# A change to a kernel

A Trainium2 kernel in raw Bass. Each change is traced through the code before it is run; then its result is given, and at the end why.

## The inputs

From the reference program:

~~~python
D_MODEL = 1024
BATCH = 1
SEQ = 1024
DEPTH = 1
CHUNK = 64
HEAD_DIM = 64
EPS = 1e-6
NEG_INF = -1e30
GDN_HEADS = D_MODEL // (2 * HEAD_DIM)
GDN_WIDTH = GDN_HEADS * HEAD_DIM
GDN_CONV = 4
SWA_Q_HEADS = D_MODEL // (2 * HEAD_DIM)
SWA_KV_HEADS = SWA_Q_HEADS // 4
SWA_WIDTH = SWA_Q_HEADS * HEAD_DIM
SWA_KV_WIDTH = SWA_KV_HEADS * HEAD_DIM
SWA_WINDOW = 128
SWA_WIN_CHUNKS = -(-SWA_WINDOW // CHUNK)
REL_BUCKETS = 32
REL_MAX_DIST = 128
MIX_WIDTH = GDN_WIDTH + SWA_WIDTH
IN_SIZES = (GDN_WIDTH, GDN_WIDTH, GDN_WIDTH, GDN_WIDTH, GDN_HEADS, GDN_HEADS, SWA_WIDTH, SWA_KV_WIDTH, SWA_KV_WIDTH)
IN_WIDTH = 4 * GDN_WIDTH + 2 * GDN_HEADS + SWA_WIDTH + 2 * SWA_KV_WIDTH
PEER_HEADS = 8
PEER_NKEYS = 128
PEER_EXPERTS = PEER_NKEYS * PEER_NKEYS
PEER_TOPK = 16
PEER_KEY_HALF = 128
PEER_BLOCK = 128
PLE_DIM = 256
kernel_name = 'hybrid_gdn_swa_peer_block'
_drawn_inputs = setup_inputs
def setup_inputs(seed: int = 0) -> dict:
    key = jax.random.key(seed)
    ks = jax.random.split(key, 21)
    f32 = jnp.float32
    L = DEPTH
    def nrm(k, shape, scale):
        return jax.random.normal(k, shape, f32) * scale
    def gain(k, shape):
        return 1.0 + 0.05 * jax.random.normal(k, shape, f32)
    return {
        'x': nrm(ks[0], (BATCH, SEQ, D_MODEL), 1.0),
        'p': nrm(ks[1], (DEPTH, BATCH, SEQ, PLE_DIM), 1.0),
        'g_mix': gain(ks[2], (L, D_MODEL)),
        'w_in': nrm(ks[3], (L, D_MODEL, IN_WIDTH), D_MODEL ** -0.5),
        'gdn_conv_w': nrm(ks[4], (L, GDN_CONV, 3 * GDN_WIDTH), GDN_CONV ** -0.5),
        'gdn_a_log': jnp.log(jax.random.uniform(ks[5], (L, GDN_HEADS), f32, 1.0, 16.0)),
        'gdn_dt_bias': jnp.log(jnp.expm1(jax.random.uniform(ks[6], (L, GDN_HEADS), f32, 1e-3, 0.1))),
        'gdn_norm_g': gain(ks[7], (L, HEAD_DIM)),
        'swa_q_norm_g': gain(ks[8], (L, HEAD_DIM)),
        'swa_k_norm_g': gain(ks[9], (L, HEAD_DIM)),
        'swa_sinks': nrm(ks[10], (L, SWA_Q_HEADS), 0.5),
        'rel_bias': nrm(ks[11], (REL_BUCKETS, SWA_Q_HEADS), 0.1),
        'w_out': nrm(ks[12], (L, MIX_WIDTH, D_MODEL), MIX_WIDTH ** -0.5),
        'g_ffn': gain(ks[13], (L, D_MODEL)),
        'peer_w_query': nrm(ks[14], (L, D_MODEL, PEER_HEADS * 2 * PEER_KEY_HALF), D_MODEL ** -0.5),
        'peer_sub_keys': nrm(ks[15], (L, 2, PEER_HEADS, PEER_NKEYS, PEER_KEY_HALF), PEER_KEY_HALF ** -0.5),
        'peer_u': nrm(ks[16], (L, PEER_EXPERTS, D_MODEL), D_MODEL ** -0.5),
        'peer_v': nrm(ks[17], (L, PEER_EXPERTS, D_MODEL), 0.3),
        'g_ple': gain(ks[18], (L, D_MODEL)),
        'ple_w_gate': nrm(ks[19], (L, D_MODEL, D_MODEL), D_MODEL ** -0.5),
        'ple_w_proj': nrm(ks[20], (L, PLE_DIM, D_MODEL), PLE_DIM ** -0.5),
    }
def setup_inputs(seed=0):
    import zlib
    import numpy as np
    out = dict(_drawn_inputs(seed))
    spreads = {}
    factors = {'swa_q_norm_g': 5.724,
     'swa_k_norm_g': 5.395,
     'swa_sinks': 8.0,
     'rel_bias': 3.615,
     'g_ple': 6.711}
    for name, (base, spread) in spreads.items():
        noise = np.random.default_rng([zlib.crc32(name.encode()), seed]).standard_normal(out[name].shape)
        drawn = base * np.exp(spread * noise) if base else spread * noise
        out[name] = __import__('jax').numpy.asarray(drawn.astype(out[name].dtype))
    for name, factor in factors.items():
        out[name] = (out[name] * factor).astype(out[name].dtype)
    return out
~~~

## The kernel

This version passes the check below. Parts that the changes do not touch are left out, as marked.

~~~python
from contextlib import ExitStack
import numpy as np
import concourse.bass as bass
from concourse import mybir
ALU = mybir.AluOpType
ACT = mybir.ActivationFunctionType
AX = mybir.AxisListType
F32 = mybir.dt.float32
U32 = mybir.dt.uint32
P = 128
D = 1024
DC = D // P
SEQ = 1024
NT = SEQ // P
# ... lines 15 to 20 left out
TOKW = 2832 - QKV
# ... lines 22 to 28 left out
RELS = 320
PLE = 256
PH = 8
NKEYS = 128
TOPK = 16
NHH = 2 * PH
SLOTS = PH * TOPK
G = 8
NG = SLOTS // G
QCOL = 256
NQ = PH * 2 * 128 // QCOL
# ... lines 40 to 51 stand in the diff
    n = np.abs(rel)
    large = exact + (np.log(np.maximum(n, 1) / exact) / np.log(REL_MAX_DIST / exact) * (half - exact)).astype(np.int32)
    return (rel > 0).astype(np.int32) * half + np.where(n < exact, n, np.minimum(large, half - 1)).astype(np.int32)
def constants():
    c = np.zeros((P, C_ALL), np.float32)
    i = np.arange(P)
    row, col = i[:, None], i[None, :]
# ... lines 59 to 65 left out
    for l in range(LEVELS):
        at = C_LEVEL + l * P
        c[:, at:at + P] = (row >> (l + 1) == col >> (l + 1)) & ((col >> l) & 1 == 1) & ((row >> l) & 1 == 0)
    w = np.arange(WIN)[None, :]
    seen = np.where(row < CHUNK, w < 2 * CHUNK, w >= CHUNK)
# ... lines 71 to 76 stand in the diff
                 swa_sinks, rel_bias, w_out, g_ffn, peer_w_query, peer_sub_keys, peer_u, peer_v, g_ple, ple_w_gate,
# ... lines 78 to 80 left out
    sub_keys, table_u, table_v = peer_sub_keys[0], peer_u[0], peer_v[0]
# ... lines 82 to 86 left out
    with ExitStack() as ctx:
        def signal(name):
            return ctx.enter_context(nc.semaphore(name))
# ... lines 90 to 123 left out
        c_pT_ready = signal("c_pT_ready")
# ... lines 125 to 138 stand in the diff
        v_landed = [signal(f"v_landed{u}") for u in range(G)]
        weights_ready = signal("weights_ready")
        diag_ready = signal("diag_ready")
# ... lines 142 to 145 left out
        vector_front = signal("vector_front")
# ... lines 147 to 197 left out
        scores_ready = signal("scores_ready")
# ... lines 199 to 219 left out
        xb_ready = signal("xb_ready")
        vector_step = signal("vector_step")
        wait_carrier = signal("wait_carrier")
        def sb(where, name, shape, dt=F32):
            return where.enter_context(nc.sbuf_tensor(name, shape, dt))
        bank = [ctx.enter_context(nc.psum_tensor(f"bank{i}", [P, 512], F32)) for i in range(6)]
        acc = ctx.enter_context(nc.psum_tensor("expert_sum", [P, D], F32))
        cst = sb(ctx, "constants", [P, C_ALL])
        ident = cst[:, C_ID:C_ID + P]
# ... lines 229 to 240 left out
        with ExitStack() as a_ctx:
# ... lines 242 to 249 left out
            a_cv = [sb(a_ctx, f"conv_sum{u}", [P, SEQ]) for u in range(2)]
# ... lines 251 to 275 stand in the diff
            vcur = sb(b_ctx, "values_here", [P, P])
        def part(kb, cols):
            return arena[:, int(kb * KB):int(kb * KB) + cols]
# ... lines 279 to 287 left out
        amT = part(37.25, 8 * P).rearrange("p (s n) -> p s n", n=P)
# ... lines 289 to 295 stand in the diff
        nwT, u_sb, v_new, o_inter = knT, part(27.25, GW), part(29.25, GW), part(0, GW)
# ... lines 297 to 302 left out
        h1 = part(11.25, D)
        n2T = part(15.25, D).rearrange("p (c n) -> p c n", n=P)
        h_junk = part(0, D)
        qr = [part(19.25 + u, QCOL) for u in range(2)]
# ... lines 307 to 313 stand in the diff
        ctop = part(7, SLOTS).rearrange("p (h k) -> p h k", k=TOPK)
        cidx = part(7.5, SLOTS).rearrange("p (h k) -> p h k", k=TOPK).bitcast(U32)
        chalf = part(8, SLOTS).rearrange("p (h k) -> p h k", k=TOPK).bitcast(U32)
        chalf_f = part(8.5, 2 * SLOTS).rearrange("p (f s) -> p f s", f=2)
        e_half = part(9.5, 2 * SLOTS).rearrange("p (f s) -> p f s", f=2)
# ... lines 319 to 360 left out
        def _(sp):
# ... lines 362 to 364 left out
            with nc.allow_non_contiguous_dma("vectors of parameters, a few KB, loaded once"):
                sp.dma_start(g_mix_c[:], g_mix[0].rearrange("(c p) -> p c", p=P)).then_inc(g_mix_loaded, 16)
                w_in_v = w_in.rearrange("(c p) n -> p c n", p=P)
                for n in range(3):
                    cols = slice(n * 512, min(n * 512 + 512, TOKW))
# ... lines 370 to 413 left out
            sp.dma_start(bias_t[:], bass.AP(tensor=rel_dram.tensor, offset=WIN - 1 - CHUNK,
                                            ap=[[RELS - 1, P], [P * RELS, NH], [1, WIN]])).then_inc(bias_loaded, 16)
# ... lines 416 to 419 left out
            def experts_store(t):
                sp.wait_ge(h2_ready, (t + 1) * 2)
                sp.dma_start(h2_dram[bass.ds(t * P, P), :], h2_sb[:]).then_inc(h2_stored, 16)
            def front_loads(t):
                at = bass.ds(t * P, P)
                sp.wait_ge(vector_front, t)
                sp.sem_inc(wait_carrier)
                sp.dma_start(qkv_in, conv_dram.rearrange("(c p) n -> p c n", p=P)[:, :, at]).then_inc(qkv_loaded, 16)
                sp.dma_start(tokp, tok_dram[at, :]).then_inc(tok_loaded, 16)
                for i in range(NQ):
# ... lines 430 to 434 left out
                    if i >= 2:
                        sp.wait_ge(query_mm, t * NQ + i - 1)
# ... lines 437 to 444 left out
            sp.wait_ge(vector_front, NT)
            sp.wait_ge(h2_stored, 16 * (NT - 2))
            sp.dma_start(g_ple_b, g_ple.broadcast_to([P, D])).then_inc(c_gain_loaded, 16)
# ... lines 448 to 458 left out
            for u in range(2):
# ... lines 460 to 504 stand in the diff
                return nc.scalar.activation(out_, in_, func, **kw)
# ... lines 506 to 510 left out
            def token_out(t, u, more=True):
                act.wait_ge(a_nT_ready, (t + u + 1) * 2)
                nc.scalar.copy(a_nT[:, :, bass.ds((t + u) * P, P)], a_nTt[u][:]).then_inc(a_nT_copied, 1)
                for n, width in enumerate((512, 512, TOKW - 1024)):
# ... lines 515 to 517 left out
                    nc.scalar.copy(a_tok[u][:, n * 512:n * 512 + width], bank[2 + n][:, 0:width]).then_inc(a_tok_ready, 1)
# ... lines 519 to 530 left out
            def channel_pair(ct):
                for u in range(2):
                    for half in range(2):
                        act.wait_ge(a_channels_mm, (ct + u) * 2 + half + 1)
                        nc.scalar.copy(a_in[u][:, CONV - 1 + half * 512:CONV - 1 + half * 512 + 512],
                                            bank[2 * u + half][:, :]).then_inc(a_in_ready, 1)
# ... lines 537 to 540 left out
            for b in range(4):
                act.wait_ge(keys_T, b + 1)
                half, h0 = b // 2, (b % 2) * 4
                nc.scalar.copy(keysT[:].rearrange("p (h f) n -> p f h n", f=2)[:, half, h0:h0 + 4, :],
                               bank[4 + b % 2][:, :].rearrange("p (h n) -> p h n", n=P)).then_inc(keysT_ready, 1)
            for h in range(NH):
                act.wait_ge(rel_mm, h + 1)
                nc.scalar.copy(rel_rows[:, h, :], bank[4 + h % 2][:, 0:RELS]).then_inc(rel_rows_ready, 1)
# ... lines 549 to 606 left out
            def piece8(t):
# ... lines 608 to 620 left out
                nc.scalar.copy(mixT[:, 0:4, :].rearrange("p s n -> p (s n)"), bank[0][:, :]).then_inc(mix_ready, 1)
# ... lines 622 to 632 left out
            def piece11(t):
                act.wait_ge(av_mm, t + 1)
                nc.scalar.copy(mixT[:, 4:8, :].rearrange("p s n -> p (s n)"), bank[5][:, :]).then_inc(mix_ready, 1)
# ... lines 636 to 639 left out
            def normed_T(t):
                for i in range(2):
                    act.wait_ge(n2_T, 2 * t + i + 1)
                    nc.scalar.copy(n2T[:, 4 * i:4 * i + 4, :].rearrange("p s n -> p (s n)"), bank[2 + i][:, :]).then_inc(n2T_ready, 1)
            def query_pair(t, pair):
                for u in range(2):
                    act.wait_ge(query_mm, NQ * t + 2 * pair + u + 1)
                    nc.scalar.copy(qr[u], bank[4 - u][:, 0:QCOL]).then_inc(qr_ready, 1)
                for u in range(2):
                    act.wait_ge(qr_T, NQ * t + 2 * pair + u + 1)
                    nc.scalar.copy(qrT[u].rearrange("p s n -> p (s n)"),
                                   bank[(5, 2)[u]][:, 0:QCOL]).then_inc(qrT_ready, 1)
                for u in range(2):
                    act.wait_ge(score_mm, NQ * t + 2 * pair + u + 1)
                    at = 2 * (2 * pair + u)
                    nc.scalar.copy(scores[:, at:at + 2, :].rearrange("p s n -> p (s n)"),
                                   bank[u][:, 0:QCOL]).then_inc(scores_ready, 1)
            def piece_gate(t, cols=slice(0, SLOTS)):
                act.wait_ge(gate_arg, 1 if cols.stop == EARLY * G else t + 2)
                f(gate_new[:, cols], gate_new[:, cols], ACT.Exp).then_inc(gate_exp, 1)
            pieces = [lambda t: (piece0(t), piece1(t)), decays_of, lambda t: (piece2(t), piece3(t)),
                      lambda t: (level(t, 1), level(t, 2)), lambda t: (level(t, 3), level(t, 4)), piece6,
                      lambda t: (attention_norm(t), piece8(t)), lambda t: (piece9(t), piece10(t)),
# ... lines 663 to 690 stand in the diff
                else:
# ... lines 692 to 701 left out
            def gate_half(k, n):
                act.wait_ge(h1_mm, 2 * NT + 2 * k + n + 1)
                act.wait_ge(c_gated, k)
# ... lines 705 to 711 stand in the diff
                elif g == NG - 1:
                    pass
# ... lines 714 to 716 left out
                else:
# ... lines 718 to 724 stand in the diff
                gate_half(NT - 1, n)
        @block.tensor
        def _(pe):
            def mm(out_, lhsT, rhs, start=True, stop=True, **kw):
                return nc.tensor.matmul(out_, lhsT, rhs, start=start, stop=stop, **kw)
# ... lines 730 to 739 left out
            def project_tile(t, u):
                first = isinstance(t, int) and t + u == 0
# ... lines 742 to 784 left out
            for h in range(NH):
                if h >= 2:
                    pe.wait_ge(rel_rows_ready, h - 1)
                mm(bank[4 + h % 2][:, 0:RELS], rel_sb[:, h:h + 1].broadcast_to([REL_BUCKETS, P]),
                   cst[0:REL_BUCKETS, C_REL:C_REL + RELS]).then_inc(rel_mm, 1)
# ... lines 790 to 793 left out
            pe.wait_ge(a_in_ready, QKV // P * 2)
            def piece0(t):
                pe.wait_ge(vector_front, t)
                pe.wait_ge(qkv_loaded, (t + 1) * 16)
                for c in range(QKV // P):
                    last = turn(bank[c // 4][:, (c % 4) * P:(c % 4) * P + P], qkv_in[:, c, :])
                    if c % 4 == 3:
                        last.then_inc(qkv_tok, 1)
# ... lines 802 to 944 left out
            def piece12(t):
                fill(2)
                pe.wait_ge(xb_ready, t + 1)
# ... lines 948 to 953 left out
            def query_pair(t, pair):
                n = NQ * t + 2 * pair
                for u in range(2):
                    fill(1)
                    pe.wait_ge(wq_loaded[u], 8 * (QKV // P) + 16 * (NQ // 2) * t + 16 * pair + 16)
                    for c in range(DC):
                        last = mm(bank[4 - u][:, 0:QCOL], n2T[:, c, :], wq[u][:, c, :], c == 0, c == DC - 1)
                    last.then_inc(query_mm, 1)
                for u in range(2):
                    fill(1)
                    pe.wait_ge(qr_ready, n + u + 1)
                    for s in range(2):
                        last = turn(bank[(5, 2)[u]][:, s * P:s * P + P], qr[u][:, s * P:s * P + P])
                    last.then_inc(qr_T, 1)
                for u in range(2):
                    fill(1)
                    pe.wait_ge(qrT_ready, n + u + 1)
                    pe.wait_ge(scores_ready, n - 1 + u if pair else NQ * t)
                    for s in range(2):
                        last = mm(bank[u][:, s * P:s * P + P], qrT[u][:, s, :], keysT[:, 2 * (2 * pair + u) + s, :])
                    last.then_inc(score_mm, 1)
            pieces = [piece0, piece1, lambda t: (piece2(t), piece3(t)), lambda t: (level(t, 1), level(t, 2)),
                      lambda t: (level(t, 3), level(t, 4)), lambda t: (piece6(t), piece7(t, 0), piece7(t, 1)), piece8,
                      lambda t: (piece9(t), piece10(t)), lambda t: (piece11(t), project_out(1)),
                      lambda t: (piece12(t), query_pair(t, 0)), lambda t: query_pair(t, 1), lambda t: query_pair(t, 2),
                      lambda t: query_pair(t, 3), lambda t: None, lambda t: None]
            def add_h1(t):
                pe.wait_ge(h2_ready, t * 2)
# ... lines 982 to 1011 stand in the diff
# ... lines 1012 to 1014 left out
            def turn_rows(k):
                pe.wait_ge(xb_ready, NT + k + 1)
# ... lines 1017 to 1021 left out
            def gate(k, n):
# ... lines 1023 to 1028 left out
            def project_p(k, n):
                pe.wait_ge(c_pT_ready, k + 1)
                for c in range(PLE // P):
                    last = mm(bank[(5, 2)[n]][:, :], c_pT[:, c, :], wp_sb[:, c, n * 512:n * 512 + 512],
                              c == 0, c == PLE // P - 1)
# ... lines 1034 to 1041 stand in the diff
                if g == NG - 1:
                    turn_p(NT - 1)
                elif g % 2:
                    turn_p(k)
                    turn_rows(k)
                    gate(k, 0)
                elif g:
# ... lines 1049 to 1056 stand in the diff
            for n in range(2):
                gate(NT - 1, n)
        @block.vector
        def _(dve):
            v = nc.vector
            counted = [0]
            def steps(t):
                counted[0] += 1
                return counted[0]
# ... lines 1066 to 1071 left out
            with dve.Fori(0, NT // 2) as pair:
                t = pair * 2
                for u in range(2):
                    dve.wait_ge(row_squares, t + u + 1)
                    mean_to_ms(a_rs[:, u:u + 1], a_ss[:, u:u + 1], D).then_inc(mean_square, 1)
# ... lines 1077 to 1079 left out
                    v.tensor_scalar(a_n[u][:], a_x[u][:], a_rs[:, u:u + 1], None, ALU.mult).then_inc(a_n_ready, 1)
                    for i in range(2):
                        dve.wait_ge(a_turned, (t + u) * 2 + i + 1)
                        v.tensor_tensor(a_nTt[u][:, 4 * i:4 * i + 4, :], bank[i][:, :].rearrange("p (c n) -> p c n", n=P),
                                             per_head(g_mix_c[:, 4 * i:4 * i + 4], 4, P), ALU.mult).then_inc(a_nT_ready, 1)
            dve.wait_ge(taps_loaded, 16 * CONV)
            with dve.Fori(0, QKV // P // 2) as pair:
                ct = pair * 2
                for u in range(2):
                    dve.wait_ge(a_in_ready, (ct + u + 1) * 2)
                    for k in range(CONV):
                        tap = conv_c[:, k, bass.ds(ct + u, 1)]
                        if k == 0:
                            ins = v.tensor_scalar(a_cv[u][:], a_in[u][:, k:k + SEQ], tap, None, ALU.mult)
                        else:
                            dve.wait_ge(a_conv_sum, (ct + u) * CONV + k)
                            ins = v.scalar_tensor_tensor(a_cv[u][:], a_in[u][:, k:k + SEQ], tap, a_cv[u][:], ALU.mult, ALU.add)
                        ins.then_inc(a_conv_sum, 1)
# ... lines 1098 to 1306 left out
            def top16(t, values, tops, indices):
                first = slice(0, 8)
# ... lines 1309 to 1314 left out
                dve.sem_inc(wait_carrier)
# ... lines 1316 to 1320 left out
                dve.sem_inc(wait_carrier)
# ... lines 1322 to 1326 left out
                dve.sem_inc(wait_carrier)
# ... lines 1328 to 1332 left out
                dve.sem_inc(wait_carrier)
# ... lines 1334 to 1337 left out
            def best_pair(t, pair):
                dve.wait_ge(scores_ready, NQ * t + 2 * pair + 2)
                dve.sem_inc(wait_carrier)
# ... lines 1341 to 1343 left out
                for i in both:
                    last = v.tensor_tensor(cand[:, i, :].rearrange("p (a b) -> p a b", b=TOPK),
                                           vtop[:, 2 * i, :].unsqueeze(2).broadcast_to([P, TOPK, TOPK]),
                                           vtop[:, 2 * i + 1, :].unsqueeze(1).broadcast_to([P, TOPK, TOPK]), ALU.add)
                last.then_inc(vector_step, 1)
                dve.wait_ge(vector_step, steps(t))
                dve.sem_inc(wait_carrier)
# ... lines 1351 to 1356 stand in the diff
                for half in range(2):
                    if half == 0:
                        ins = v.tensor_scalar(chalf[:, hs, :], cidx[:, hs, :], 4, None, ALU.logical_shift_right)
                    else:
                        ins = v.tensor_scalar(chalf[:, hs, :], cidx[:, hs, :], TOPK - 1, None, ALU.bitwise_and)
                    ins.then_inc(vector_step, 1)
# ... lines 1363 to 1387 stand in the diff
                dve.wait_ge(gate_exp, 1 if h1 == 2 else t + 2)
                v.reduce_sum(g_sum[:, h0:h1], by_head, AX.X).then_inc(vector_step, 1)
                dve.wait_ge(vector_step, steps(t))
                v.reciprocal(g_inv[:, h0:h1], g_sum[:, h0:h1]).then_inc(vector_step, 1)
                dve.wait_ge(vector_step, steps(t))
                v.tensor_tensor(by_head, by_head, per_head(g_inv[:, h0:h1], h1 - h0, TOPK), ALU.mult).then_inc(signal_done, 1)
            pieces = [lambda t: (piece0(t), piece1(t)), decays_of, lambda t: (piece2(t), piece3(t)),
                      lambda t: (level(t, 1), level(t, 2)), lambda t: (level(t, 3), level(t, 4)),
                      lambda t: (level(t, 5), piece7(t, 0), piece7(t, 1)), lambda t: (attention_norm(t), piece8(t)),
# ... lines 1397 to 1451 stand in the diff
                if q == 1:
                    best_pair(0, 2)
# ... lines 1454 to 1467 stand in the diff
                dve.wait_ge(root, 5 * NT + k + 1)
# ... lines 1469 to 1471 left out
                v.scalar_tensor_tensor(c_n, ple_rows(k), c_rs, g_ple_b, ALU.mult, ALU.mult).then_inc(xb_ready, 1)
# ... lines 1473 to 1475 left out
            def result(k):
# ... lines 1477 to 1479 left out
                for n in range(2):
                    half = slice(n * 512, n * 512 + 512)
                    last = v.tensor_tensor(c_o[k % 2][:, half], c_e[:, half], bank[(5, 2)[n]][:, :], ALU.mult)
                last.then_inc(c_gated, 1)
                dve.wait_ge(c_gated, k + 1)
# ... lines 1485 to 1493 stand in the diff
                    normed_rows(0)
                elif g % 2:
                    if k:
                        result(k - 1)
# ... lines 1498 to 1504 stand in the diff
_INS = ["x", "p", "g_mix", "w_in", "gdn_conv_w", "gdn_a_log", "gdn_dt_bias", "gdn_norm_g", "swa_q_norm_g", "swa_k_norm_g",
# ... lines 1506 to 1520 left out
~~~

## The check

Each version is built for the chip and then run in the instruction-level simulator with its race detector on. The run must end, and the outputs must be finite and agree with the reference within bounds. A version can fail by a data race, a semaphore race, a deadlock, NaN or inf, wrong values, a read of memory that it has not written, or a refusal by the build. The simulator fills memory that was never written with NaN and refuses most reads of bytes that still belong to an earlier tile.

## Change 1, to the kernel above

~~~diff
--- before.py
+++ after.py
@@ -40,12 +40,17 @@
 LEAST = -3.0e38
 NP = NT * NG
 EARLY = 2 * TOPK // G
+B = 64
+NB = P // B
+PAIRS = G // NB
+GP = G // 2
 C_ID, C_TRIL, C_BLOCK, C_ONES, C_CH0, C_CH1 = (P * i for i in range(6))
 C_LEVEL = 6 * P
 C_WIN = C_LEVEL + LEVELS * P
 C_IOTA = C_WIN + WIN
 C_REL = C_IOTA + TOPK
-C_ALL = C_REL + RELS
+C_REP = C_REL + RELS
+C_ALL = C_REP + B
 def t5_bucket(rel):
     half = REL_BUCKETS // 2
     exact = half // 2
@@ -71,6 +76,7 @@
     c[:, C_WIN:C_WIN + WIN] = np.where(seen, 0.0, MASKED)
     c[:, C_IOTA:C_IOTA + TOPK] = np.arange(TOPK)
     rel = np.arange(RELS) - (WIN - 1)
+    c[:, C_REP:C_REP + B] = row % B == col[:, :B]
     c[:REL_BUCKETS, C_REL:C_REL + RELS] = t5_bucket(rel)[None, :] == np.arange(REL_BUCKETS)[:, None]
     return c
 def block_kernel(nc, x, p, g_mix, w_in, gdn_conv_w, gdn_a_log, gdn_dt_bias, gdn_norm_g, swa_q_norm_g, swa_k_norm_g,
@@ -125,14 +131,17 @@
         c_proj_mm = signal("c_proj_mm")
         c_gated = signal("c_gated")
         gelu = signal("gelu")
-        ids_taken = signal("ids_taken")
-        first_ids_ready = signal("first_ids_ready")
-        first_ids_taken = signal("first_ids_taken")
-        inputs_ready = signal("inputs_ready")
+        eid_ready = signal("eid_ready")
+        ids_mm = signal("ids_mm")
+        ids_ready = signal("ids_ready")
+        first_gates = signal("first_gates")
+        gates_mm = signal("gates_mm")
+        gates_out = signal("gates_out")
+        rows_mm = signal("rows_mm")
+        rows_ready = signal("rows_ready")
         h2_stored = signal("h2_stored")
         h1_added = signal("h1_added")
         h2_ready = signal("h2_ready")
-        group_ids_ready = signal("group_ids_ready")
         u_used = signal("u_used")
         u_landed = [signal(f"u_landed{u}") for u in range(G)]
         v_used = signal("v_used")
@@ -251,25 +260,24 @@
             a_out = [sb(a_ctx, f"conv_out{u}", [P, SEQ]) for u in range(2)]
         with ExitStack() as b_ctx:
             KB = 256
-            arena = sb(b_ctx, "arena", [P, 49 * KB + 64])
+            arena = sb(b_ctx, "arena", [P, 45 * KB + 64])
             wq = [sb(b_ctx, f"w_query{u}", [P, DC, QCOL]) for u in range(2)]
             u_ring = sb(b_ctx, "u_rows", [P, G, D])
             v_ring = sb(b_ctx, "v_rows", [P, G, D])
             xb_new = sb(b_ctx, "ffn_in_new", [P, D])
-            xb = sb(b_ctx, "ffn_in", [P, D])
-            diag = sb(b_ctx, "weight_diagonals", [P, G, P])
+            xb = sb(b_ctx, "ffn_in", [P, NB, D])
+            diag = sb(b_ctx, "weight_diagonals", [P, 2, G, B])
             h2_sb = xb_new
             w_out_sb = sb(b_ctx, "w_out_sb", [P, DC, D])
             keysT = sb(b_ctx, "keys_by_channel", [P, NHH, P])
             g_ffn_b = sb(b_ctx, "g_ffn_rows", [P, D])
             eid_new = sb(b_ctx, "expert_id_new", [P, SLOTS])
-            eid = sb(b_ctx, "expert_id", [P, SLOTS], U32)
+            eid = sb(b_ctx, "expert_id", [P, 2, SLOTS], U32)
             gate_new = sb(b_ctx, "gate_new", [P, SLOTS])
-            gate = sb(b_ctx, "gate", [P, SLOTS])
-            hid = sb(b_ctx, "hidden", [P, SLOTS])
-            gel = sb(b_ctx, "gelu", [P, SLOTS])
-            act_w = sb(b_ctx, "expert_weight", [P, SLOTS])
-            ids = sb(b_ctx, "group_ids", [P, 4, G], U32)
+            gate = sb(b_ctx, "gate", [P, 2, SLOTS])
+            hid = sb(b_ctx, "hidden", [P, 2, G])
+            gel = sb(b_ctx, "gelu", [P, 2, G])
+            act_w = sb(b_ctx, "expert_weight", [P, 2, G])
             state = sb(b_ctx, "gdn_state", [P, 4, HD])
             kwin = sb(b_ctx, "key_window", [P, WIN])
             vprev = sb(b_ctx, "values_before", [P, P])
@@ -289,7 +297,7 @@
         square = part(37.25, 8 * P)
         qkT = part(41.25, 8 * P).rearrange("p (s n) -> p s n", n=P)
         gdiag = part(41.25, 8 * P).rearrange("p (s n) -> p s n", n=P)
-        mixT = part(45.25, 8 * P).rearrange("p (s n) -> p s n", n=P)
+        mixT = part(37.25, 8 * P).rearrange("p (s n) -> p s n", n=P)
         invT = part(11.25, 8 * P).rearrange("p (s n) -> p s n", n=P)
         step_x = part(15.25, 8 * P).rearrange("p (s n) -> p s n", n=P)
         inv = decT
@@ -307,7 +315,7 @@
         qrT = [part(21.25 + u, QCOL).rearrange("p (s n) -> p s n", n=P) for u in range(2)]
         scores = part(25.25, NHH * P).rearrange("p (s n) -> p s n", n=P)
         cand = part(33.25, PH * 256).rearrange("p (h n) -> p h n", n=256)
-        onehot = part(41.25, 2 * D).rearrange("p (h k a) -> p h k a", h=PH, k=TOPK)
+        onehot = part(41.25, D).rearrange("p (h k a) -> p h k a", h=PH // 2, k=TOPK)
         vtop = part(4, NHH * TOPK).rearrange("p (s k) -> p s k", k=TOPK)
         itop = part(5, NHH * TOPK).rearrange("p (s k) -> p s k", k=TOPK).bitcast(U32)
         itop_f = part(6, NHH * TOPK).rearrange("p (s k) -> p s k", k=TOPK)
@@ -460,45 +468,32 @@
                 sp.wait_ge(rows_stored[u], 16 * NT)
         @block.gpsimd
         def _(pool):
-            def take_ids(t):
-                pool.wait_ge(vector_front, t + 1)
-                pool.sem_inc(wait_carrier)
-                nc.gpsimd.tensor_copy(eid[:], eid_new[:]).then_inc(ids_taken, 1)
-                pool.wait_ge(ids_taken, t + 1)
+            def id_of(q, j):
+                e, g = divmod(q, NG)
+                return eid[:, e % 2, g * G + j:g * G + j + 1]
             def gather_u(q, pair):
                 if q:
                     pool.wait_ge(u_used, (q - 1) * G + 2 * pair + 2)
                     pool.sem_inc(wait_carrier)
                 for j in range(2 * pair, 2 * pair + 2):
                     nc.gpsimd.indirect_dma_start(
-                        u_ring[:, j, :], None, table_u, bass.IndirectOffsetOnAxis(ids[:, q % 4, j:j + 1], 0)).then_inc(u_landed[j], 16)
+                        u_ring[:, j, :], None, table_u, bass.IndirectOffsetOnAxis(id_of(q, j), 0)).then_inc(u_landed[j], 16)
             def gather_v(q, pair):
                 if q:
-                    pool.wait_ge(v_used, (q - 1) * G + 2 * pair + 2)
+                    pool.wait_ge(v_used, (q - 1) * PAIRS + pair + 1)
                     pool.sem_inc(wait_carrier)
                 for j in range(2 * pair, 2 * pair + 2):
                     nc.gpsimd.indirect_dma_start(
-                        v_ring[:, j, :], None, table_v, bass.IndirectOffsetOnAxis(ids[:, q % 4, j:j + 1], 0)).then_inc(v_landed[j], 16)
-            pool.wait_ge(first_ids_ready, 1)
-            nc.gpsimd.tensor_copy(eid[:, 0:EARLY * G], eid_new[:, 0:EARLY * G]).then_inc(first_ids_taken, 1)
-            pool.wait_ge(first_ids_taken, 1)
+                        v_ring[:, j, :], None, table_v, bass.IndirectOffsetOnAxis(id_of(q, j), 0)).then_inc(v_landed[j], 16)
             for q in range(NP):
                 e, g = divmod(q, NG)
-                late = g == 0 and e > 0
-                if late:
-                    for pair in range(G // 2):
-                        gather_v(q - 1, pair)
-                if late or q == EARLY:
-                    take_ids(e)
-                nc.gpsimd.tensor_copy(ids[:, q % 4, :], eid[:, g * G:g * G + G]).then_inc(group_ids_ready, 1)
-                pool.wait_ge(group_ids_ready, q + 1)
-                pool.sem_inc(wait_carrier)
-                for pair in range(G // 2):
-                    if q and not late:
-                        gather_v(q - 1, pair)
+                if q == 0 or q == EARLY or (e and g == 0):
+                    pool.wait_ge(ids_ready, 1 if q == 0 else e + 2)
+                    pool.sem_inc(wait_carrier)
+                for pair in range(PAIRS):
                     gather_u(q, pair)
-            for pair in range(G // 2):
-                gather_v(NP - 1, pair)
+                for pair in range(PAIRS):
+                    gather_v(q, pair)
         @block.scalar
         def _(act):
             def f(out_, in_, func, **kw):
@@ -663,28 +658,47 @@
                       lambda t: (piece11(t), piece12(t)), lambda t: (normed_T(t), query_pair(t, 0)),
                       lambda t: query_pair(t, 1), lambda t: query_pair(t, 2), lambda t: query_pair(t, 3),
                       lambda t: None, piece_gate]
+            def take_ids(t, n, cols):
+                act.wait_ge(ids_mm, n)
+                nc.scalar.copy(eid[:, t % 2, cols], bank[4][:, cols]).then_inc(ids_ready, 1)
+            def take_gates(t, n, cols):
+                act.wait_ge(gates_mm, n)
+                nc.scalar.copy(gate[:, t % 2, cols], bank[4][:, SLOTS + cols.start:SLOTS + cols.stop]).then_inc(gates_out, 1)
+            def take_rows(t):
+                for b in range(NB):
+                    if t:
+                        act.wait_ge(u_used, t * SLOTS - NB + b + 1)
+                    for n in range(2):
+                        act.wait_ge(rows_mm, 2 * NB * t + 2 * b + n + 1)
+                        nc.scalar.copy(xb[:, b, n * 512:n * 512 + 512], bank[2 * b + n][:, :]).then_inc(rows_ready, 1)
             def experts(q):
-                cols = (q % NG) * G
-                act.wait_ge(u_used, q * G + G)
-                f(gel[:, cols:cols + G], hid[:, cols:cols + G], ACT.Gelu).then_inc(gelu, 1)
-                act.wait_ge(weights_ready, q + 1)
-                for j in range(G):
-                    if q:
-                        act.wait_ge(v_used, (q - 1) * G + j + 1)
-                    f(diag[:, j, :], ident, ACT.Copy, scale=act_w[:, cols + j:cols + j + 1]).then_inc(diag_ready, 1)
+                for half in range(2):
+                    cols = slice(half * GP, half * GP + GP)
+                    act.wait_ge(u_used, q * G + cols.stop)
+                    f(gel[:, q % 2, cols], hid[:, q % 2, cols], ACT.Gelu).then_inc(gelu, 1)
+            first, rest, whole = slice(0, EARLY * G), slice(EARLY * G, SLOTS), slice(0, SLOTS)
             for piece in pieces[:9]:
                 piece(0)
             normed_T(0)
-            for pair in range(3):
+            for pair in range(4):
                 query_pair(0, pair)
-            piece_gate(0, slice(0, EARLY * G))
-            query_pair(0, 3)
-            for q in range(1, (NT - 1) * NG):
-                experts(q - 1)
+            take_rows(0)
+            piece_gate(0, first)
+            take_ids(0, 1, first)
+            take_gates(0, 1, first)
+            for q in range((NT - 1) * NG):
+                experts(q)
                 if q == 1:
-                    piece_gate(0, slice(EARLY * G, SLOTS))
+                    piece_gate(0, rest)
+                    take_ids(0, 2, rest)
+                    take_gates(0, 2, rest)
                 for i in front_piece(q):
                     pieces[i](q // NG + 1)
+                if q % NG == NG - 2:
+                    take_ids(q // NG + 1, q // NG + 3, whole)
+                    take_gates(q // NG + 1, q // NG + 3, whole)
+                if q % NG == NG - 1:
+                    take_rows(q // NG + 1)
             def gate_norm(k):
                 if k == NT - 1:
                     act.wait_ge(h2_ready, 2 * NT)
@@ -705,7 +719,7 @@
                 f(c_e[:, n * 512:n * 512 + 512], bank[3 + n][:, :], ACT.Sigmoid).then_inc(c_gate, 1)
             act.wait_ge(vector_front, NT)
             for g in range(NG):
-                experts((NT - 1) * NG + g - 1)
+                experts((NT - 1) * NG + g)
                 k = (g - 1) // 2
                 if g == 0:
                     gate_norm(0)
@@ -718,7 +732,6 @@
                     if k + 1 < NT - 1:
                         gate_norm(k + 1)
                     gate_half(k, 1)
-            experts(NP - 1)
             gate_norm(NT - 1)
             gate_T(NT - 1)
             for n in range(2):
@@ -982,30 +995,63 @@
                 for n in range(2):
                     last = mm(acc[:, n * 512:n * 512 + 512], ident, h1[:, n * 512:n * 512 + 512], True, False)
                 last.then_inc(h1_added, 1)
+            def to_pairs(dst, src, cols):
+                for b in range(NB):
+                    for s in range(NB):
+                        last = mm(bank[4][s * B:s * B + B, dst + cols.start + b:dst + cols.stop:NB], ident[:, b * B:b * B + B],
+                                  src[:, cols.start + s:cols.stop:NB])
+                return last
+            def ids_to_pairs(n, cols):
+                pe.wait_ge(eid_ready, n)
+                to_pairs(0, eid_new, cols).then_inc(ids_mm, 1)
+            def gates_to_pairs(cols):
+                to_pairs(SLOTS, gate_new, cols).then_inc(gates_mm, 1)
+            def rows_to_pairs(t):
+                pe.wait_ge(xb_ready, t + 1)
+                pe.wait_ge(scores_ready, NQ * (t + 1))
+                for b in range(NB):
+                    for n in range(2):
+                        mm(bank[2 * b + n][:, :], ident[:, b * B:b * B + B].unsqueeze(1).broadcast_to([P, NB, B]),
+                           xb_new[:, n * 512:n * 512 + 512]).then_inc(rows_mm, 1)
             def expert_slots(q):
                 t, g = divmod(q, NG)
                 if g == 0:
                     add_h1(t)
-                for j in range(G):
-                    pe.wait_ge(v_landed[j], (q + 1) * 16)
-                    pe.wait_ge(diag_ready, q * G + j + 1)
+                for pair in range(PAIRS):
+                    for b in range(NB):
+                        pe.wait_ge(v_landed[pair * NB + b], (q + 1) * 16)
+                    pe.wait_ge(diag_ready, 2 * q + (pair * NB) // GP + 1)
                     for n in range(2):
-                        last = mm(acc[:, n * 512:n * 512 + 512], diag[:, j, :], v_ring[:, j, n * 512:n * 512 + 512],
-                                  False, g == NG - 1 and j == G - 1)
+                        for b in range(NB):
+                            last = mm(acc[b * B:b * B + B, n * 512:n * 512 + 512], diag[:, q % 2, pair * NB + b, :],
+                                      v_ring[:, pair * NB + b, n * 512:n * 512 + 512], False,
+                                      g == NG - 1 and pair == PAIRS - 1)
                     last.then_inc(v_used, 1)
-                    yield
-            slots = iter(())
             def fill(n):
-                for _ in range(n):
-                    next(slots, None)
+                pass
             pe.wait_ge(rel_rows_ready, NH)
+            first, rest, whole = slice(0, EARLY * G), slice(EARLY * G, SLOTS), slice(0, SLOTS)
             for piece in pieces:
                 piece(0)
-            for q in range(1, (NT - 1) * NG):
-                slots = expert_slots(q - 1)
+            rows_to_pairs(0)
+            ids_to_pairs(1, first)
+            pe.wait_ge(first_gates, 1)
+            gates_to_pairs(first)
+            for q in range((NT - 1) * NG):
+                t = q // NG + 1
                 for i in front_piece(q):
-                    pieces[i](q // NG + 1)
-                fill(G)
+                    pieces[i](t)
+                if q == 1:
+                    ids_to_pairs(3, rest)
+                    pe.wait_ge(vector_front, 1)
+                    gates_to_pairs(rest)
+                if q % NG == NG - 2:
+                    ids_to_pairs(2 * t + 3, whole)
+                    pe.wait_ge(vector_front, t + 1)
+                    gates_to_pairs(whole)
+                if q % NG == NG - 1:
+                    rows_to_pairs(t)
+                expert_slots(q)
             def turn_p(k):
                 pe.wait_ge(rows_in[k % 2], ple_loaded(k))
                 pe.wait_ge(c_gated, k)
@@ -1034,8 +1080,6 @@
                 last.then_inc(c_proj_mm, 1)
             pe.wait_ge(vector_front, NT)
             for g in range(NG):
-                slots = expert_slots((NT - 1) * NG + g - 1)
-                fill(G)
                 if g == 1:
                     pe.wait_ge(c_w_loaded, 32)
                 k = (g - 1) // 2
@@ -1049,8 +1093,7 @@
                     project_p(k, 0)
                     project_p(k, 1)
                     gate(k, 1)
-            slots = expert_slots(NP - 1)
-            fill(G)
+                expert_slots((NT - 1) * NG + g)
             for n in range(2):
                 project_p(NT - 1, n)
             turn_rows(NT - 1)
@@ -1351,6 +1394,7 @@
                 top16(t, [cand[:, i, :] for i in both], [ctop[:, i, :] for i in both], [cidx[:, i, :] for i in both])
             def pick(t, h0, nh):
                 hs, cols = slice(h0, h0 + nh), slice(h0 * TOPK, (h0 + nh) * TOPK)
+                fill(2)
                 key_numbers = itop_f[:, 2 * h0:2 * (h0 + nh), :]
                 v.tensor_copy(key_numbers, itop[:, 2 * h0:2 * (h0 + nh), :]).then_inc(vector_step, 1)
                 dve.wait_ge(vector_step, steps(t))
@@ -1363,25 +1407,26 @@
                     dve.wait_ge(vector_step, steps(t))
                     v.tensor_copy(chalf_f[:, half, cols], chalf[:, hs, :].rearrange("p h k -> p (h k)")).then_inc(vector_step, 1)
                     dve.wait_ge(vector_step, steps(t))
-                    v.tensor_tensor(onehot[:, hs].rearrange("p h k a -> p (h k) a"),
+                    v.tensor_tensor(onehot[:, 0:nh].rearrange("p h k a -> p (h k) a"),
                                     cst[:, C_IOTA:C_IOTA + TOPK].unsqueeze(1).broadcast_to([P, nh * TOPK, TOPK]),
                                     chalf_f[:, half, cols].unsqueeze(2).broadcast_to([P, nh * TOPK, TOPK]),
                                     ALU.is_equal).then_inc(vector_step, 1)
                     dve.wait_ge(vector_step, steps(t))
                     by_half = key_numbers.rearrange("p (h f) k -> p f h k", f=2)[:, half]
-                    v.tensor_tensor(onehot[:, hs], onehot[:, hs], by_half.unsqueeze(2).broadcast_to([P, nh, TOPK, TOPK]),
+                    v.tensor_tensor(onehot[:, 0:nh], onehot[:, 0:nh], by_half.unsqueeze(2).broadcast_to([P, nh, TOPK, TOPK]),
                                     ALU.mult).then_inc(vector_step, 1)
                     dve.wait_ge(vector_step, steps(t))
-                    v.reduce_sum(e_half[:, half, cols], onehot[:, hs].rearrange("p h k a -> p (h k) a"),
+                    v.reduce_sum(e_half[:, half, cols], onehot[:, 0:nh].rearrange("p h k a -> p (h k) a"),
                                  AX.X).then_inc(vector_step, 1)
                     dve.wait_ge(vector_step, steps(t))
-                dve.wait_ge(ids_taken, t)
+                if t:
+                    dve.wait_ge(ids_mm, t + 1)
                 ins = v.scalar_tensor_tensor(eid_new[:, cols], e_half[:, 0, cols], float(NKEYS), e_half[:, 1, cols],
                                              ALU.mult, ALU.add)
-                ins.then_inc(first_ids_ready if h0 == 0 else vector_step, 1)
-                if h0:
-                    dve.wait_ge(vector_step, steps(t))
+                ins.then_inc(eid_ready, 1)
             def gates(t, h0, h1, signal_done):
+                if t:
+                    dve.wait_ge(gates_mm, t + 1)
                 by_head = gate_new[:, h0 * TOPK:h1 * TOPK].rearrange("p (h k) -> p h k", k=TOPK)
                 v.tensor_tensor(by_head, ctop[:, h0:h1, :], ctop[:, h0:h1, 0:1].broadcast_to([P, h1 - h0, TOPK]),
                                 ALU.subtract).then_inc(gate_arg, 1)
@@ -1397,55 +1442,54 @@
                       lambda t: (piece9(t), piece10(t)), lambda t: (residual(t, 0), residual(t, 1), piece12(t)),
                       lambda t: None, lambda t: best_pair(t, 0), lambda t: best_pair(t, 1), lambda t: best_pair(t, 2),
                       lambda t: (best_pair(t, 3), pick(t, 0, 4)), lambda t: (pick(t, 4, 4), gates(t, 0, PH, vector_front))]
-            def publish(t):
-                dve.wait_ge(vector_front, t + 1)
-                dve.wait_ge(u_used, t * SLOTS)
-                v.tensor_copy(xb[:], xb_new[:]).then_inc(inputs_ready, 1)
-                dve.wait_ge(inputs_ready, t + 1)
-            def publish_gate(t):
-                dve.wait_ge(weights_ready, t * NG)
-                v.tensor_copy(gate[:], gate_new[:]).then_inc(vector_step, 1)
-                dve.wait_ge(vector_step, steps(t))
-            def expert_weights(q):
-                cols = slice((q % NG) * G, (q % NG) * G + G)
-                dve.wait_ge(gelu, q + 1)
-                v.tensor_tensor(act_w[:, cols], gel[:, cols], gate[:, cols], ALU.mult).then_inc(weights_ready, 1)
+            def expert_weights(q, half):
+                e, g = divmod(q, NG)
+                cols = slice(half * GP, half * GP + GP)
+                dve.wait_ge(gelu, 2 * q + half + 1)
+                v.tensor_tensor(act_w[:, q % 2, cols], gel[:, q % 2, cols], gate[:, e % 2, g * G + cols.start:g * G + cols.stop],
+                                ALU.mult).then_inc(weights_ready, 1)
+                dve.wait_ge(weights_ready, 2 * q + half + 1)
+                if q >= 2:
+                    dve.wait_ge(v_used, (q - 2) * PAIRS + (half + 1) * PAIRS // 2)
+                v.tensor_tensor(diag[:, q % 2, cols, :], cst[:, C_REP:C_REP + B].unsqueeze(1).broadcast_to([P, GP, B]),
+                                act_w[:, q % 2, cols].unsqueeze(2).broadcast_to([P, GP, B]), ALU.mult).then_inc(diag_ready, 1)
             def expert_dots(q):
+                e, g = divmod(q, NG)
+                if g == 0:
+                    dve.wait_ge(gates_out, e + 2 if e else 1)
+                if q == EARLY:
+                    dve.wait_ge(gates_out, 2)
                 for j in range(G):
+                    if g == 0 and j < NB:
+                        dve.wait_ge(rows_ready, 2 * NB * e + 2 * j + 2)
                     dve.wait_ge(u_landed[j], (q + 1) * 16)
-                    col = (q % NG) * G + j
-                    v.tensor_tensor_reduce(u_ring[:, j, :], u_ring[:, j, :], xb[:], 1.0, 0.0, ALU.mult, ALU.add,
-                                           hid[:, col:col + 1]).then_inc(u_used, 1)
-                    yield
-            dots = iter(())
+                    v.tensor_tensor_reduce(u_ring[:, j, :], u_ring[:, j, :], xb[:, j % NB, :], 1.0, 0.0, ALU.mult, ALU.add,
+                                           hid[:, q % 2, j:j + 1]).then_inc(u_used, 1)
+            def second_half(q):
+                yield
+                expert_weights(q, 1)
+                yield
+            pending = iter(())
             def fill(n):
                 for _ in range(n):
-                    next(dots, None)
+                    next(pending, None)
             def experts_out(t):
-                dve.wait_ge(v_used, (t + 1) * SLOTS)
+                dve.wait_ge(v_used, (t + 1) * SLOTS // NB)
+                if t < NT - 1:
+                    dve.wait_ge(rows_mm, 2 * NB * (t + 2))
                 for n in range(2):
                     v.tensor_copy(h2_sb[:, n * 512:n * 512 + 512], acc[:, n * 512:n * 512 + 512]).then_inc(h2_ready, 1)
-            def begin(q):
-                fill(2)
-                if q:
-                    expert_weights(q - 1)
-                e, g = divmod(q, NG)
-                if e and g == 0:
-                    publish_gate(e)
-                if e and g == 1:
-                    experts_out(e - 1)
             for piece in pieces[:10]:
                 piece(0)
             best_pair(0, 0)
             pick(0, 0, 2)
-            gates(0, 0, 2, vector_step)
-            dve.wait_ge(vector_step, steps(0))
-            v.tensor_copy(xb[:], xb_new[:])
-            v.tensor_copy(gate[:, 0:EARLY * G], gate_new[:, 0:EARLY * G]).then_inc(vector_step, 1)
-            dve.wait_ge(vector_step, steps(0))
+            gates(0, 0, 2, first_gates)
             for q in range((NT - 1) * NG):
-                dots = expert_dots(q)
-                begin(q)
+                expert_dots(q)
+                expert_weights(q, 0)
+                pending = second_half(q)
+                if q and q % NG == 0:
+                    experts_out(q // NG - 1)
                 if q == 0:
                     best_pair(0, 1)
                     pick(0, 2, 2)
@@ -1454,14 +1498,9 @@
                     best_pair(0, 3)
                     pick(0, 4, 4)
                     gates(0, 2, PH, vector_front)
-                    dve.wait_ge(vector_front, 1)
-                    v.tensor_copy(gate[:, EARLY * G:SLOTS], gate_new[:, EARLY * G:SLOTS]).then_inc(inputs_ready, 1)
-                    dve.wait_ge(inputs_ready, 1)
                 for i in front_piece(q):
                     pieces[i](q // NG + 1)
-                fill(G)
-                if q % NG == NG - 1:
-                    publish(q // NG + 1)
+                fill(2)
             def normed_rows(k):
                 dve.wait_ge(row_squares, 2 * NT + k + 1)
                 mean_to_ms(c_rs, c_ss, D).then_inc(mean_square, 1)
@@ -1485,9 +1524,11 @@
                 v.tensor_tensor(c_o[k % 2], c_o[k % 2], ple_rows(k), ALU.add).then_inc(c_out_ready, 1)
             for g in range(NG):
                 q = (NT - 1) * NG + g
-                dots = expert_dots(q)
-                begin(q)
-                fill(G)
+                expert_dots(q)
+                expert_weights(q, 0)
+                if g == 0:
+                    experts_out(NT - 2)
+                expert_weights(q, 1)
                 k = (g - 1) // 2
                 if g == 0:
                     dve.wait_ge(c_gain_loaded, 16)
@@ -1498,7 +1539,6 @@
                     take_pT(k)
                 elif k + 1 < NT - 1:
                     normed_rows(k + 1)
-            expert_weights(NP - 1)
             experts_out(NT - 1)
             normed_rows(NT - 1)
             result(NT - 1)
~~~

### Trace

1. The hunks, in order.
 - Constants: `B = 64`, `NB = 2`, `PAIRS = 4`, `GP = 4`, and a 64-column block at `C_REP`.
 - Signals: `eid_ready`, `ids_mm`, `ids_ready`, `first_gates`, `gates_mm`, `gates_out`, `rows_mm`, `rows_ready` replace the pool's id signals.
 - Buffers: arena 4 KiB smaller. `xb` is [P,2,D], `diag` [P,2,8,64], `eid` and `gate` doubled, `hid`, `gel`, `act_w` small rings. `mixT` moves to 37.25, `onehot` is halved.
 - Pool: gathers index `eid` directly.
 - ACT: `take_ids` and `take_gates` read bank 4; `take_rows` reads banks 0 to 3; `experts` works in halves.
 - PE: `to_pairs` writes bank 4, `rows_to_pairs` writes banks 0 to 3, `expert_slots` writes 64-partition halves of `acc`.
 - DVE: `pick`, `gates`, `expert_weights` (which now builds `diag`), `expert_dots`, `experts_out`; the tail is reordered.

2. Layout of pairs. `to_pairs` writes partition s*64+i, column 2m+b, from `src` token b*64+i, slot 2m+s. `take_rows` puts token b*64+i at partition s*64+i of `xb[:, b]`, because the stationary operand repeats `ident[:, b*B:b*B+B]` twice. The dot for column j uses `xb[:, j % NB, :]`, so b = j%2. `diag` has its weight at column p%64, so the matmul sums both s into `acc[b*B:...]`. The slots 2m and 2m+1 of each token are both covered. The arithmetic is right.

3. Accumulation. `add_h1` issues start=True over all 128 partitions of each `acc` bank, then all expert matmuls use start False at output partitions 0 or 64. The Trainium skill's PSUM page says bits are per quadrant and column, and all are set by `add_h1`. M = 64 at partition 64 is a legal column tile. This closes.

4. Counts for ids. `eid_ready`: tile 0 gives 1, 2, 3, and tile t reaches 2t+3. PE waits 1, 3, `2 * t + 3`. `ids_mm` is 1, 2, then t+2; ACT waits 1, 2, `q // NG + 3`, which is 3 for t=1. The pool waits `ids_ready` 1 at q=0, 2 at q=4, e+2 later. DVE `pick(t)` waits `ids_mm` t+1. All agree. `gates_mm` and `gates_out` follow the same sequence; DVE waits 1, 2 at q=4, then e+2.

5. Counts for groups. `gelu`, `weights_ready`, `diag_ready` are two per group; PE waits 2q+1 for pairs 0 and 1, 2q+2 for pairs 2 and 3. `v_used` is four per group: DVE waits (q-2)*4+2 or +4 before rewriting `diag[:, q%2]`. `experts_out(0)` waits 128/2 = 64 = 16*4. `experts_out(t)` also waits `rows_mm` 4(t+2), so `xb_new` is not overwritten before tile t+1's rows are read. For t=0 that is 8, after `rows_to_pairs(1)` at q=15. These close.

6. Rewrite of `xb`. `take_rows(1)` waits `u_used` 127 for b=0 and 128 for b=1. The last dot with b=0 is j=6, number 127. Correct.

7. Do banks 0 to 3 get rewritten before ACT has read the rows? `piece0` on PE waits only `vector_front` and `qkv_loaded`, then turns into banks 0 to 2. At q=15, `rows_to_pairs(1)` is followed by `expert_slots(15)`, and `diag_ready` 32 does not depend on `rows_ready` of tile 1. If `front_piece(16)` holds piece 0, nothing printed orders the two. If it is empty, `expert_slots(16)` waits `diag_ready`, which follows dots gated by `rows_ready` 6 and 8, and the access is safe. The body of `front_piece` is left out. The old ACT and PE loops began at q=1, so q=0 at least is empty. This stays open.

8. Placement at q=14. PE, ACT and the pool need tile t's final ids there, so the last front piece must fall no later than q%16 = 14. That also rests on `front_piece`. No deadlock can be claimed from printed lines.

9. `mixT` at 37.25 to 41.25 shares bytes with `square`, `amT` and the end of `cand` (33.25 to 41.25). `cand` is written in `best_pair`, after DVE's residual for the same tile, hence after the projection that reads `mixT`. The last reads of `amT` and `square` are in omitted lines.

10. Bank 4, ids against gates. PE runs `to_pairs(0, eid_new, cols).then_inc(ids_mm, 1)`, then `pe.wait_ge(first_gates, 1)` or `pe.wait_ge(vector_front, ...)`, then `to_pairs(SLOTS, gate_new, cols)`. Both write `bank[4]`, columns 0 to 127 and 128 to 255. ACT answers `ids_mm` with `nc.scalar.copy(eid[:, t % 2, cols], bank[4][:, cols])`. Does anything make PE's gate matmuls wait for that copy? The copy increments `ids_ready`, and only the pool waits on it. `first_gates` and `vector_front` come from DVE's `gates`, which depends on ACT only through `gate_exp`. That increment is issued by `piece_gate`, which stands before `take_ids` in ACT's program. No chain runs from the copy to the gate matmuls.

11. The bytes are disjoint, but the bank and all four quadrants are the same. The PSUM page of the Trainium skill says that a TensorE write with a ScalarE read in one bank and quadrant raises a collision even at disjoint columns, and that the guard goes by bank and quadrant, not by address.

12. Can it overlap in time? For the first slots, ACT copies right after its Exp while DVE still has a reduce, a reciprocal and a multiply to do, so the copy probably ends first. At q=1, PE runs its front pieces before `ids_to_pairs(3, rest)`. If they include `piece0(1)`, PE has already waited `vector_front` 1. The later `pe.wait_ge(vector_front, 1)` is then free, and the gate matmuls follow the id matmuls at once while ACT starts its 96-column copy. The same happens wherever PE arrives late at q%16 = 14, behind `expert_slots`.

13. Query reuse of bank 4. `query_pair` waits `qr_ready` after writing bank 4, so ids cannot overtake the query copy. `rows_to_pairs` waits `scores_ready` 8(t+1), and banks 2 and 3 are released by `qrT_ready` and `qr_ready`. These close.

14. Weighing. Layout, counts and ring reuse hold. The unordered pair certain from the printed lines is PE's gate matmuls against ACT's id copy in bank 4, with possible overlap at q=1. Step 7's bank 0 to 2 reuse is a second, conditional one. The doubt is whether disjoint columns in one bank are reported. The forecast is a data race of the bank-conflict kind.

Verdict before the run: it fails with a data race (chance of passing: 38 in 100).

### Result

The version was refused by the build.

~~~text
AssertionError: matmul: the stationary operand (lhsT) lowers to [[2128, 128], [0, 2], [1, 64]], which must be a [K, M] pattern with exactly one free dimension (got 3 dims including the partition dim); slice or rearrange lhsT so its free dims merge (the compiler back end: "RHS AP can only have one free dimension")
  line 739, in block_kernel: @block.tensor
  line 1036, in _: rows_to_pairs(0)
  line 1014, in rows_to_pairs: mm(bank[2 * b + n][:, :], ident[:, b * B:b * B + B].unsqueeze(1).broadcast_to([P, NB, B]),
  line 742, in mm: return nc.tensor.matmul(out_, lhsT, rhs, start=start, stop=stop, **kw)
~~~

## Trying a fix

The build refuses the stationary operand of the matmul in `rows_to_pairs`, reached through the wrapper `mm` from `rows_to_pairs(0)`. In `[[2128, 128], [0, 2], [1, 64]]` the first pair is the 128 partitions of the constants, whose row is 2128 elements, and the other two are free dimensions. They come from `ident[:, b * B:b * B + B].unsqueeze(1).broadcast_to([P, NB, B])`: `NB` = 2 copies at step 0 of `B` = 64 columns at step 1. A run of 64 followed by a return to its start cannot merge into one dimension. The repair has to put the same 64 token rows at partitions 0 to 63 and 64 to 127 without a repeated stationary pattern. Two matmuls with the plain 64-column slice, one per `s`, do so, as `to_pairs` already does. `rows_mm` must still rise once per bank. The other printed new matmuls use single-dimension stationary operands.

~~~diff
--- before.py
+++ after.py
@@ -1012,6 +1012,8 @@
                 for b in range(NB):
                     for n in range(2):
-                        mm(bank[2 * b + n][:, :], ident[:, b * B:b * B + B].unsqueeze(1).broadcast_to([P, NB, B]),
-                           xb_new[:, n * 512:n * 512 + 512]).then_inc(rows_mm, 1)
+                        for s in range(NB):
+                            last = mm(bank[2 * b + n][s * B:s * B + B, :], ident[:, b * B:b * B + B],
+                                      xb_new[:, n * 512:n * 512 + 512])
+                        last.then_inc(rows_mm, 1)
             def expert_slots(q):
                 t, g = divmod(q, NG)
~~~

Each stationary operand now has one free dimension of 64, and the two outputs cover disjoint quadrants, so neither `start=True` harms the other. Four increments of `rows_mm` per tile keep every count. The refusal should go. It may have hidden the bank 4 hazard of steps 10 to 12, the open reuse of banks 0 to 2 in step 7, or a deadlock at `q == 1`, where `take_ids` precedes the front pieces on ACT but follows them on PE. Those risks outweigh. Chance of passing: 30 in 100.

The patched version failed with a data race.

~~~text
PsumBankConflict: PSUM bank conflict (core 0): PE WRITE(bank4) and the earlier Activation READ(bank4) both use PSUM bank 4, partitions 0-31, and nothing orders them: the earlier instruction is Activation instruction #192 and engine PE is only synchronized with Activation instructions through #191. Two engines may not access one 2048-byte PSUM bank within the same 32-partition quadrant at the same time, reads included and whether or not their bytes overlap (here partitions 0-127 on Activation and 0-63 on PE): the bank is one single-ported RAM per partition and the hardware does not arbitrate. On trn2 the NEFF runs to completion and NRT reports TRAINIUM_NC_ERROR_TYPE_PSUM_COLLISION (NRT_EXEC_COMPLETED_WITH_ERR, code 1004), a colliding read can return corrupted data and a colliding Activation or DVE write is mostly dropped; measured for every pairing of a PE write, an Activation read or write and a DVE read or write in one block, clean across quadrants and across banks. Order the two with a semaphore wait, or put them on different banks. (neuron-cc's scheduler fences such pairs, in a pa
~~~

### A second try, on top of the first

The first fault is gone: the kernel builds and runs, and a fault that the refusal hid now shows, the one of trace steps 10 and 11. Activation #192 reads bank 4 on partitions 0-127, and PE, synchronized only through #191, writes partitions 0-63 of it. That fits `take_ids`, which follows the Exp whose `gate_exp` reaches PE through DVE and `first_gates`; the write is then the first matmul of `gates_to_pairs`. The message is cut after that. PE needs the count of `ids_ready` before each gate transfer: 1, 2, then t + 2. The same slip is possible after the row copies in banks 0 to 2 (step 7), so PE also waits on `rows_ready`, and it waits on `gates_out` after the gate copy in bank 4; those copies already raise both. No new semaphore is needed.

~~~diff
--- before.py
+++ after.py
@@ -1005,6 +1005,8 @@
                 pe.wait_ge(eid_ready, n)
                 to_pairs(0, eid_new, cols).then_inc(ids_mm, 1)
-            def gates_to_pairs(cols):
+            def gates_to_pairs(n, cols):
+                pe.wait_ge(ids_ready, n)
                 to_pairs(SLOTS, gate_new, cols).then_inc(gates_mm, 1)
+                pe.wait_ge(gates_out, n)
             def rows_to_pairs(t):
                 pe.wait_ge(xb_ready, t + 1)
@@ -1016,4 +1018,5 @@
                                       xb_new[:, n * 512:n * 512 + 512])
                         last.then_inc(rows_mm, 1)
+                pe.wait_ge(rows_ready, 2 * NB * (t + 1))
             def expert_slots(q):
                 t, g = divmod(q, NG)
@@ -1039,5 +1042,5 @@
             ids_to_pairs(1, first)
             pe.wait_ge(first_gates, 1)
-            gates_to_pairs(first)
+            gates_to_pairs(1, first)
             for q in range((NT - 1) * NG):
                 t = q // NG + 1
@@ -1047,9 +1050,9 @@
                     ids_to_pairs(3, rest)
                     pe.wait_ge(vector_front, 1)
-                    gates_to_pairs(rest)
+                    gates_to_pairs(2, rest)
                 if q % NG == NG - 2:
                     ids_to_pairs(2 * t + 3, whole)
                     pe.wait_ge(vector_front, t + 1)
-                    gates_to_pairs(whole)
+                    gates_to_pairs(t + 2, whole)
                 if q % NG == NG - 1:
                     rows_to_pairs(t)
~~~

Every ACT copy out of banks 0 to 4 in the printed transfers now ends before PE writes there again. The counts match one increment per id or gate copy and four per tile of rows. `take_rows(t)` needs only dots that DVE runs before its own waits on this PE work, so the new waits should not close a cycle. What remains is the order at `q == 1`, `mixT` at 37.25 over left-out readers, and later races. The chance is moderate. Chance of passing: 57 in 100.

The patched version passed the check.

The run passed in the simulator; the patched version was not run on a chip. The wait on `ids_ready` cures the reported conflict. The waits on `gates_out` and `rows_ready` were not tested alone and add more order than needed: PE holds `expert_slots` at `q % NG == NG - 1` until the row copies end. That overlap could stay with the wait on `rows_ready` at the head of `piece0`, provided that no left-out PE line writes banks 0 to 3 earlier. The forecast's "needs only dots" is false: `take_rows` also waits on `rows_mm`.

## Why change 1 failed

The deciding rule comes from the build's message: lhsT must be a [K, M] pattern with exactly one free dimension, and two free dims with counts above 1 merge only where the outer step equals the inner step times the inner count. Before the change no matmul filled `xb`: DVE did so with a `tensor_copy`.

The second fault falls under the PSUM page of the Trainium skill: two engines' accesses to one bank and quadrant need an order even at disjoint columns. Before the change ids and gates were copied within SBUF and met no bank.

On a chip. The build refuses this version, so no program exists and nothing reaches a chip.

The trace in hindsight. Step 2 went wrong. It noted that "the stationary operand repeats `ident[:, b*B:b*B+B]` twice", used that to prove the layout, and closed with "The arithmetic is right". It assumed without checking that a matmul accepts such a view as lhsT.

Writing the view out as steps and counts would have shown two free dims. The kernel's existing `rel_sb[:, h:h + 1].broadcast_to([REL_BUCKETS, P])` also broadcasts a stationary operand, but that is one free dim of step 0 and count 128. It is no precedent for the new form. Step 3 checked the legality of the output tile only.

Steps 10 and 11 named a real second fault: once the operand was mended, the run reported a bank 4 conflict that fits their pair. Step 12 weighed whether the two overlap in time, and step 14 doubted whether disjoint columns are reported. The checker asks only whether anything orders the two. The forecast of a data race was still wrong for this version, because not every operand had been cleared for the build. Step 8 left a deadlock open; the patched version ran to the end. Step 8 also erred about the pool: its printed wait for the ids of tile t stands at q = 16t, where `g == 0`, and not at q%16 = 14. Step 7's reuse of banks 0 to 2 was never tested without the added wait.

To carry over. When a change gives a matmul a new stationary operand, write out its [step, count] pairs and check that the free dims merge into one. A step-0 repeat in front of a run of several columns does not.
